# A change to a kernel

A Trainium2 kernel in raw Bass. Each change is traced through the code before it is run; then its result is given, and at the end why.

## The inputs

From the reference program:

~~~python
D_MODEL = 2048
BATCH = 1
SEQ = 256
DEPTH = 1
N_BRANCHES = 3
POOL_WINDOWS = (2, 4, 8, 16)
N_POOL_GROUPS = 4
POOL_DIM = D_MODEL // 2
POOL_GROUP_DIM = POOL_DIM // N_POOL_GROUPS
CONV_DIM = D_MODEL // 2
CONV_WIDTH = 3
N_HEADS = 8
HEAD_DIM = 128
N_KV_HEADS = 2
GROUP = N_HEADS // N_KV_HEADS
ATTN_DIM = N_HEADS * HEAD_DIM
IDX_HEADS = 16
IDX_DIM = 64
TOPK_MAX = 256
Q_BLOCK = 128
NUM_BUCKETS = 32
MAX_EXACT = NUM_BUCKETS // 2
MAX_DISTANCE = 128
BRANCH_DIM = D_MODEL // 2
MLP_HIDDEN = 4 * D_MODEL
NORM_EPS = 1e-6
IN_SPLITS = (POOL_DIM, CONV_DIM, CONV_DIM, CONV_DIM, ATTN_DIM, N_KV_HEADS * HEAD_DIM,
             N_KV_HEADS * HEAD_DIM, IDX_HEADS * IDX_DIM, IDX_DIM, IDX_HEADS)
IN_WIDTH = sum(IN_SPLITS)
CTX_LEN = 256
GRID_W = 64
ATT_W = (3 * D_MODEL) // 4
N_Q_HEADS = ATT_W // HEAD_DIM
N_KV_HEADS_2 = 4
Q_PER_KV = N_Q_HEADS // N_KV_HEADS_2
KV_W = N_KV_HEADS_2 * HEAD_DIM
FNET_W = D_MODEL // 4
N_FNET_GROUPS = 4
FNET_GROUP = FNET_W // N_FNET_GROUPS
def setup_inputs(seed=0):
    out = dict(first_inputs(seed))
    for name, value in second_inputs(seed + 1).items():
        if name != "x":
            out[name + "_2"] = value
    return out
def setup_inputs(seed=0):
    import zlib
    import numpy as np
    out = dict(_drawn_inputs(seed))
    spreads = {}
    factors = {'ctx_2': 5.758,
     'b_ada_2': 8.0,
     'norm_g_2': 8.0,
     'q_norm_g_2': 8.0,
     'k_norm_g_2': 8.0,
     'final_g_2': 5.563}
    for name, (base, spread) in spreads.items():
        noise = np.random.default_rng([zlib.crc32(name.encode()), seed]).standard_normal(out[name].shape)
        drawn = base * np.exp(spread * noise) if base else spread * noise
        out[name] = __import__('jax').numpy.asarray(drawn.astype(out[name].dtype))
    for name, factor in factors.items():
        out[name] = (out[name] * factor).astype(out[name].dtype)
    return out
~~~

## The kernel

This version passes the check below. Parts that the changes do not touch are left out, as marked.

~~~python
import math
from collections import defaultdict
from contextlib import ExitStack
import numpy as np
import concourse.bass as bass
from concourse import mybir
from concourse.alu_op_type import AluOpType as ALU
ACT = mybir.ActivationFunctionType
AX = mybir.AxisListType.X
F32 = mybir.dt.float32
F32R = mybir.dt.float32r
D = 2048
# ... lines 13 to 45 left out
RELEASES = {"copy": 2, "kk": 2, "vw": 2, "pool": 2, "cu": 2, "cc": 2, "cb": 2, "gate": 4, "br": 2, "wo": 2, "up": 2, "dn": 2,
# ... lines 47 to 55 left out
        self.sem, self.n = sem, 0
# ... lines 57 to 59 left out
def job_list(a):
# ... lines 61 to 64 left out
    jobs = [Job("qi0", "W", "x0", w_in, blk(5632), "copy", fresh=True),
            Job("qi1", "W", "x0", w_in, blk(6144), "copy"),
            Job("kk", "W", "x0", w_in, [(5120, 256), (6656, 64), (6656, 64)], "kk"),
            Job("vw", "T", "x0", w_in, [(5376, 256), (6720, 16)], "vw"),
# ... lines 69 to 74 left out
    jobs += [Job("q0", "W", "x0", w_in, blk(4096), "copy"), Job("q1", "W", "x0", w_in, blk(4608), "copy")]
# ... lines 76 to 80 left out
    jobs += [Job("kc", "T", "ctx", w_in2, blk(1536), "qk", ("kc", 0), fresh=True)]
# ... lines 82 to 84 left out
    jobs += [Job("vc", "T", "ctx", w_in2, blk(2048), "v", "vc"),
# ... lines 86 to 92 left out
             Job("zb", "W", "x2", w_in2, blk(4608), "silu", 12),
# ... lines 94 to 99 left out
    def pa(c):
        return [Job(f"pa{c}", "W", "att", a["w_proj_a_2"][0], blk(512 * c), "pa", c, nkt=12, fresh=c == 0)]
    jobs += g2(0) + g2(1) + pa(0) + pa(1) + g2(2) + pa(2) + g2(3) + pa(3)
    jobs += [Job(f"o2{c}", "T", "mg", a["w_out_2"][0], blk(512 * c), "o2", c, fresh=c == 0) for c in range(4)]
    return jobs
def program(nc, a, out, scratch_e, scratch_x):
    ctx = ExitStack()
    with ctx:
        ctx.enter_context(nc.allow_low_precision("float32 values are kept in two exact float32r parts"))
        jobs = job_list(a)
        chunks, of, given = [], {}, [0, 0]
        for i, j in enumerate(jobs):
            of[j.name] = j
            j.pair, j.first = i % 2, len(chunks)
            chunks += [(j, k) for k in range(0, j.nkt, KC)]
            j.end = len(chunks)
            j.before = given[j.pair]
            given[j.pair] += RELEASES[j.ep]
            j.after = given[j.pair]
        NQ = len(chunks)
        ends = {j.end - 1: j for j in jobs}
        ada_after = defaultdict(list)
        n = 0
# ... lines 123 to 129 stand in the diff
        ada_at = {}
        for q in range(NQ):
            loads.append(("w", q))
            for i in ada_after[q]:
                ada_at[i] = q
                loads.append(("ada", i))
        pe_at, act_at, dve_at = defaultdict(list), defaultdict(list), defaultdict(list)
        def side(table, q, part, *arg):
            table[q].append((part, arg))
        side(pe_at, 5, "vectors_b")
        side(dve_at, 6, "vectors_b", 0)
        side(act_at, 6, "vectors_b")
        side(dve_at, 7, "vectors_b", 1)
        for q in range(5):
            side(pe_at, q, "turn_x", q + 3)
            side(act_at, q, "turn_x", q + 3)
            side(dve_at, q, "turn_x", q + 3)
        side(pe_at, 7, "bias_row")
# ... lines 148 to 162 stand in the diff
            side(dve_at, q + 3, "pool_low", g)
        for b in range(2):
            for c in range(4):
                side(dve_at, of[f"cc{b}"].end + 1 + c, "conv_taps", b, c)
        for i in range(4):
            q = of["q1"].end + 2 + 10 * i
            for h in (2 * i, 2 * i + 1):
                side(pe_at, q, "scores1", h)
# ... lines 171 to 181 stand in the diff
                side(dve_at, ada_at[8 * j + 7] - 2 + f, "ada_quarters", j, f)
# ... lines 183 to 189 stand in the diff
            side(dve_at, of["wo3"].end + tt, "x1_add", tt)
            q = of["wo3"].end + 1 + tt
            side(act_at, q, "x1_square", tt)
            side(dve_at, q, "row_var", 2, tt)
            side(dve_at, q + 1, "row_norm", 2, tt)
            q = of["dn33"].end + 1 + tt
            side(dve_at, q, "mlp_add", tt)
            q = of["dn33"].end + 2 + tt
# ... lines 198 to 217 stand in the diff
            for h in (2 * i, 2 * i + 1):
                side(pe_at, q, "scores2", h)
                side(dve_at, q + 1, "softmax2_max", h)
                side(act_at, q + 1, "softmax2_exp", h)
                side(dve_at, q + 1, "softmax2_scale", h)
                side(pe_at, q + 3, "turn2", h)
                side(act_at, q + 4, "turn2", h)
                side(pe_at, q + 6, "values2", h)
# ... lines 226 to 237 stand in the diff
        def sb(name, shape, dt=F32):
            size = 4 * int(np.prod(shape[1:]))
            t = at(name, shape, top[0], dt)
            top[0] += (size + 31) // 32 * 32
            return t
        raw = [sb(f"raw{i}", [128, KC, 512]) for i in range(NRAW)]
        def line(shift):
            top[0] += (shift - top[0]) % 256
            return top[0]
        def split_buffers(name, stand):
            w = {"T": [], "W": []}
            for i in range(NSPL):
                o = line(64)
                for mode, shift in (("T", 0), ("W", stand)):
                    w[mode].append(at(f"{name}{mode}{i}", [128, KC, 512], o + shift, F32R))
                top[0] = o + stand + 4 * KC * 512
            return w
        whi, wlo = split_buffers("whi", 64), split_buffers("wlo", 192)
        op0_at = line(64)
        op0h, op0l = sb("op0h", [128, 16, 256], F32R), sb("op0l", [128, 16, 256], F32R)
        op1_at = line(64)
        op1h, op1l = sb("op1h", [128, 16, 256], F32R), sb("op1l", [128, 16, 256], F32R)
# ... lines 260 to 304 left out
        vc = bg("vc", [128, 2, 512], 4)
        X = bg("X", [128, 2, 2048], 8)
        macc = bg("macc", [128, 2, 2048], 24)
        hch, hcl = bg("hch", [128, 16, 256], 40, F32R), bg("hcl", [128, 16, 256], 56, F32R)
        g1b = bg("g1b", [128, 2048], 0)
        ctxs = at("ctxs", [128, 2, 2048], op0_at)
# ... lines 311 to 324 left out
        gbc = bg("gbc", [128, 2048], 0)
        X2 = bg("X2", [128, 2, 2048], 8)
# ... lines 327 to 343 left out
            return ps[:, :].rearrange("p (k t) -> p k t", k=2)
        def sem(name):
            return ctx.enter_context(nc.semaphore("s_" + name))
        s_raw = [sem(f"raw{i}") for i in range(NRAW)]
        s_hi, s_lo, s_pe = sem("chunk_high"), sem("chunk_low"), sem("chunk_done")
        s_pair = [sem("pair0_read"), sem("pair1_read")]
        s_ada, s_adam, s_adav, s_a5 = sem("ada_block"), [sem("gate_summed0"), sem("gate_summed1")], sem("gate_added"), sem("gate_bias")
        s_adaq, s_adaf = sem("ada_quarters"), sem("ada_folded")
        s_acol = sem("ada_columns")
        s_dve = sem("dve_step")
        s_const = sem("pool_constants")
        s_x = [sem("x_rows0"), sem("x_rows1")]
        s_va, s_vb, s_ident = sem("vectors_a"), sem("vectors_b"), sem("ident")
        s_vst, s_vat, s_vsu, s_vbt, s_csig, s_csil = sem("va_turned"), sem("vat"), sem("vb_turned"), sem("vbt"), sem("c_sigmoid"), sem("c_silu")
        s_cm, s_gqk, s_oneh, s_relb, s_pm, s_pw = sem("cm"), sem("gqk"), sem("oneh"), sem("rel_bias"), sem("recip"), sem("pw")
        s_sumsq, s_var, s_rstd, s_rows = sem("row_squares"), sem("variance"), sem("rstd"), sem("rows_normed")
        s_x0n, s_o2first = sem("x0_rows_normed"), sem("o2_first_rows")
        s_turn, s_turned, s_oper = sem("x_turned"), sem("x_scaled"), sem("x_operand")
        s_skew, s_erow, s_erow_v, s_erow_w, s_bt = sem("bias_copies"), sem("bias_row"), sem("bias_row_read"), sem("bias_row_stored"), sem("bias_table")
        s_idx, s_idxr, s_idxs, s_mk = sem("index_dots"), sem("index_relu"), sem("index_sum"), sem("mask")
        s_v1 = sem("v1")
        s_winr, s_pwm, s_psc, s_phi, s_plo = sem("pool_window"), sem("pool_weight"), sem("pool_scaled"), sem("pool_high"), sem("pool_operand")
        s_cy, s_chi, s_clo = sem("conv_taps"), sem("conv_high"), sem("conv_operand")
# ... lines 367 to 373 stand in the diff
        s_gained, s_dnsq, s_x2 = sem("gain_used"), sem("down_square"), sem("x2_rows")
        s_xw, s_xr2 = sem("x2_stored"), sem("x2_again")
        s_rope, s_fft = sem("rope_tables"), sem("fft_tables")
        s_qksq, s_qks, s_rot, s_qkt, s_qkr = sem("qk_square"), sem("qk_scaled"), sem("qk_rotated"), sem("qk_turned"), sem("qk_ready")
        s_sig = sem("z_sigmoid")
        s_sc2, s_max2, s_exp2, s_p2, s_tr2, s_trr2, s_av2, s_atv, s_ahi, s_att = (
            sem("scores2"), sem("max2"), sem("exp2"), sem("prob2"), sem("prob2_turned"), sem("prob2_read"), sem("values2"), sem("att_gated"),
            sem("att_high"), sem("att_operand"))
        s_ft, s_ftr, s_fd, s_fv, s_fhi, s_four = (
            sem("fourier_t"), sem("fourier_t_read"), sem("fourier_d"), sem("four_gated"), sem("four_high"), sem("four_operand"))
        s_mgv, s_mghi, s_mg = sem("mg_value"), sem("mg_high"), sem("mg_operand")
        s_fgb, s_o2v, s_o2sq, s_o2g, s_fin, s_fina = (
            sem("final_gain"), sem("x3_rows"), sem("x3_square"), sem("x3_gained"), sem("out_rows0"), sem("out_rows1"))
        s_out = [sem(f"out{i}") for i in range(4)]
        norms = [("x0", 0), ("x0", 1), ("ctx", 0), ("ctx", 1), ("mixed", 0), ("mixed", 1), ("x1", 0), ("x1", 1), ("kc", 0), ("kc", 1),
                 ("mlp", 0), ("mlp", 1), ("x2", 0), ("x2", 1), ("k", 0), ("k", 1), ("qq0", 0), ("qq0", 1), ("qq1", 0), ("qq1", 1),
                 ("qq2", 0), ("qq2", 1), ("x3", 0), ("x3", 1)]
        norm_no = {v: i + 1 for i, v in enumerate(norms)}
        QK = ("kc", "k", "qq0", "qq1", "qq2")
        SILU = ("za0", "za1", "zb", "za2")
        ROWS = ("x0", "ctx", "x1", "x2")
        def norm_col(name, tt):
            w = 4 if name in QK else 1
# ... lines 397 to 400 left out
        def _(sp):
# ... lines 402 to 406 left out
            sp.dma_start(vst[0:64, :], a["norm_gains"].rearrange("l g (r c) -> (l g r) c", c=128)).then_inc(s_va, 16)
            sp.dma_start(vst[64:112, :], a["b_gate"].rearrange("l g (r c) -> (l g r) c", c=128)).then_inc(s_va, 16)
            for i, (kind, m) in enumerate(loads):
                if i == 4:
# ... lines 411 to 416 left out
                    sp.dma_start(vsu[82:114, :], a["b_ada_2"][:, 0:4096].rearrange("l (r c) -> (l r) c", c=128)).then_inc(s_vb, 16)
# ... lines 418 to 432 left out
                    sp.dma_start(raw[i % NRAW][:, :, :], wa[:, k:k + KC, 512 * j:512 * j + 512]).then_inc(s_raw[i % NRAW], 16)
            rows = out[0].rearrange("(t p) n -> p t n", p=128)
            for i, (tt, c0, c1) in enumerate(((0, 1536, 2048), (0, 0, 1536), (1, 1024, 2048), (1, 0, 1024))):
                if i == 3:
                    sp.wait_ge(s_fina, 1)
                else:
                    sp.wait_ge(s_fin, (1, 2, 4)[i])
                sp.dma_start(rows[:, tt, c0:c1], X2[:, tt, c0:c1]).then_inc(s_out[i], 16)
            for i in range(4):
                sp.wait_ge(s_out[i], 16)
        landed, fills = {}, [0] * NRAW
        for i, (kind, m) in enumerate(loads):
            fills[i % NRAW] += 16 * (len(chunks[m][0].cols) if kind == "w" else 1)
            landed[kind, m] = (i % NRAW, fills[i % NRAW])
        @block.gpsimd
        def _(pool):
            def rstd(name, tt):
                r = norm_no[name, tt]
                dst = norm_col(name, tt)[1]
                pool.wait_ge(s_var, r)
                pool.tensor_tensor(dst, dst, mhalf[:, 0:dst.shape[-1]], ALU.pow).then_inc(s_rstd, 1)
            def ada_sum(j):
# ... lines 455 to 461 stand in the diff
            pool.wait_ge(s_const, 1)
            rstd("x0", 0)
            rstd("x0", 1)
            pool.wait_ge(s_raw[0], 16)
            pool.dma_start(oneh[0:32, :], a["k_onehot"]).then_inc(s_oneh, 16)
            pool.dma_start(cm[:, :, :], a["k_cm"].rearrange("p (t s) -> p t s", t=2)).then_inc(s_cm, 16)
            pool.dma_start(gqk[:, 0, :], a["q_norm_g_2"].partition_broadcast(128).rearrange("p a n -> p (a n)")).then_inc(s_gqk, 16)
            pool.dma_start(gqk[:, 1, :], a["k_norm_g_2"].partition_broadcast(128).rearrange("p a n -> p (a n)")).then_inc(s_gqk, 16)
            pool.dma_start(recip[:, :], a["k_recip"]).then_inc(s_pm, 16)
            pool.dma_start(a5[0:32, 0:8], a["rel_bias"]).then_inc(s_relb, 16)
            pool.wait_ge(s_sumsq, 2)
            pool.dma_start(pw[:, :, :, :], a["pool_w"].rearrange("l g (c p) d -> p (l g) c d", p=128)).then_inc(s_pw, 16)
            pool.wait_ge(s_erow_v, 1)
            pool.dma_start(bass.AP(scratch_e.tensor, 8 * SKEW, [[384, 8], [1, 384]]), erow[0:8, :]).then_inc(s_erow_w, 16)
            pool.wait_ge(s_pe, of["pool1"].first)
            pool.wait_ge(s_erow_w, 16)
            pool.dma_start(bass.AP(scratch_e.tensor, 0, [[SKEW, 8], [513, 128], [1, 384]]),
                           bass.AP(scratch_e.tensor, 8 * SKEW, [[384, 8], [0, 128], [1, 384]])).then_inc(s_skew, 16)
# ... lines 480 to 492 stand in the diff
            rstd("x1", 1)
            rstd("kc", 0)
            rstd("kc", 1)
            pool.wait_ge(s_acol, 1)
            for c in range(4):
                if c >= 2:
                    pool.wait_ge(s_gained, c - 1)
                else:
                    pool.wait_ge(s_pe, of["dn23"].end)
                src = a["norm_gains"][0, 3:4, 512 * c:512 * c + 512].partition_broadcast(128).rearrange("p a n -> p (a n)")
                pool.dma_start(tmp[c % 2][:, :], src).then_inc(s_gain[c % 2], 16)
            rstd("mlp", 0)
            rstd("mlp", 1)
            pool.wait_ge(s_x2, 2)
            pool.dma_start(scratch_x.rearrange("(t p) n -> p t n", p=128), X[:, :, :]).then_inc(s_xw, 16)
            rstd("x2", 0)
            rstd("x2", 1)
            pool.wait_ge(s_pe, of["vc"].end)
            pool.dma_start(rct[:, :, :], a["k_rc"].rearrange("p (t n) -> p t n", t=2)).then_inc(s_rope, 16)
            pool.dma_start(rst[:, :, :], a["k_rs"].rearrange("p (t n) -> p t n", t=2)).then_inc(s_rope, 16)
            pool.dma_start(cst[:, :, :], a["k_cs"].rearrange("p (t n) -> p t n", t=2)).then_inc(s_fft, 16)
            pool.dma_start(cdt[:, :, :], a["k_cd"].rearrange("p (t n) -> p t n", t=2)).then_inc(s_fft, 16)
# ... lines 515 to 527 stand in the diff
            rstd("x3", 0)
            rstd("x3", 1)
        @block.tensor
        def _(pe):
            def turn_x(u):
                s, kp = u // 8, u % 8
                src = (x0, ctxs, macc, macc)[s]
                ps = bank[4 + u % 4]
                if s == 0:
                    if kp == 3:
                        pe.wait_ge(s_vat, 1)
                    pe.wait_ge(s_x0n, kp // 2 + 2)
                elif kp == 0:
                    pe.wait_ge(s_rows, 2 * s)
                if kp >= 4:
                    pe.wait_ge(s_turned, u - 3)
                elif kp == 0 and s == 1:
                    pe.wait_ge(s_ya, 8)
                    pe.wait_ge(s_acol, 1)
                elif s == 2:
                    pe.wait_ge(s_turned, u - 3)
                elif kp == 0 and s == 3:
                    pe.wait_ge(s_qkr, 2)
# ... lines 551 to 592 left out
            def scores1(h):
                ps = bank[4 + h % 2]
                if h == 0:
                    pe.wait_ge(s_pair[of["q0"].pair], of["q0"].after)
                    pe.wait_ge(s_pair[of["q1"].pair], of["q1"].after)
                    pe.wait_ge(s_idxr, 12)
                if h >= 2:
                    pe.wait_ge(s_ya, h - 1)
                pe.matmul(ps[:, 0:128], qb[:, h, 0:128], kt1[:, h // 4, 0:128], start=True, stop=True)
                pe.matmul(ps[:, 128:384], qb[:, h, 128:256], kt1[:, h // 4, 0:256], start=True, stop=True).then_inc(s_sc1, 1)
            def turn1(h):
# ... lines 604 to 608 left out
            def values1(h):
# ... lines 610 to 615 left out
            def turn_qk(s, tt):
# ... lines 617 to 658 left out
            def values2(h):
                e, kv = h % 2, h // 3
                ps = bank[4 + 2 * e]
                for tt in range(2):
                    p = tmp[2 * e + tt]
                    pe.wait_ge(s_trr2, 2 * h + tt + 1)
                    for st in range(4):
                        vv = vx if st < 2 else vc
                        mm = pe.matmul(ps[:, 128 * tt:128 * tt + 128], vv[:, st % 2, 128 * kv:128 * kv + 128], p[:, 128 * st:128 * st + 128],
                                       start=st == 0, stop=st == 3)
                mm.then_inc(s_av2, 1)
# ... lines 670 to 680 left out
            def fourier_d(g):
# ... lines 682 to 687 left out
            parts = {"turn_x": turn_x, "vectors_b": vectors_b, "bias_row": bias_row, "ada_fold": ada_fold, "index_dots": index_dots, "pool_weight": pool_weight,
                     "scores1": scores1, "turn1": turn1, "values1": values1, "turn_x": turn_x,
                     "turn_qk": turn_qk, "scores2": scores2, "turn2": turn2, "values2": values2, "fourier_t": fourier_t, "fourier_d": fourier_d}
            def operand_wait(job, k):
# ... lines 692 to 697 left out
                elif job.x == "ya":
                    pe.wait_ge(s_ya, k + 2)
                elif job.x == "mix":
                    pe.wait_ge(s_mix, k // 2 + 1)
# ... lines 702 to 709 left out
            def chunk(q, tts=(0, 1)):
# ... lines 711 to 719 left out
                for kk in range(KC):
                    ka, first, last = job.kt0 + k + kk, k + kk == 0, k + kk == job.nkt - 1
                    if job.mode == "T":
                        for tt in tts:
                            o = banks[tt][:, 0:job.n]
                            th, tl = xh[:, ka, 128 * tt:128 * tt + 128], xl[:, ka, 128 * tt:128 * tt + 128]
                            pe.matmul(o, th, h[:, kk, 0:job.n], start=first, stop=False, skip_group_check=True)
                            pe.matmul(o, th, l[:, kk, 0:job.n], start=False, stop=False, skip_group_check=True)
                            mm = pe.matmul(o, tl, h[:, kk, 0:job.n], start=False, stop=last, skip_group_check=True)
                    else:
                        for m in range(job.n // 128):
                            o = banks[m // 2][:, 256 * (m % 2):256 * (m % 2) + 256]
                            wh, wl = h[:, kk, 128 * m:128 * m + 128], l[:, kk, 128 * m:128 * m + 128]
                            pe.matmul(o, wh, xh[:, ka, :], start=first and m % 2 == 0, stop=False, skip_group_check=True)
                            pe.matmul(o, wh, xl[:, ka, :], start=False, stop=False, skip_group_check=True)
                            mm = pe.matmul(o, wl, xh[:, ka, :], start=False, stop=last, skip_group_check=True)
                if 1 in tts:
                    mm.then_inc(s_pe, 1)
                elif q == NQ - 1:
                    mm.then_inc(s_o2first, 1)
            pe.wait_ge(s_ident, 16)
            pe.wait_ge(s_va, 32)
            pe.transpose(bank[7][:, 0:112], vst[0:112, :], ident[0:112, 0:112]).then_inc(s_vst, 1)
            turn_x(0)
            turn_x(1)
            turn_x(2)
            assert not any(pe_at[q] for q in range(NQ - NSPL, NQ))
            for q in range(NQ - NSPL):
                for name, arg in pe_at[q]:
                    parts[name](*arg)
                chunk(q)
            for tt in range(2):
                for q in range(NQ - NSPL, NQ):
                    chunk(q, (tt,))
        @block.scalar
        def _(act):
            def high(q):
                job, k = chunks[q]
                i, v = landed["w", q]
                act.wait_ge(s_raw[i], v)
                if q >= NSPL:
                    act.wait_ge(s_pe, q - NSPL + 1)
                act.activation(whi[job.mode][q % NSPL][:, :, 0:job.n], raw[i][:, :, 0:job.n], ACT.Copy).then_inc(s_hi, 1)
# ... lines 763 to 771 stand in the diff
                act.wait_ge(s_x1, tt + 1)
                square(X, macc[:, tt, :], "x1", tt)
            def x2_square(tt):
                act.wait_ge(s_x2, tt + 1)
                square(X, macc[:, tt, :], "x2", tt)
            def turn_x(u):
                s, kp = u // 8, u % 8
                ps, tm = bank[4 + u % 4], tmp[2 + u % 2]
                act.wait_ge(s_turn, u + 1)
                if kp >= 2:
                    act.wait_ge(s_oper, u - 1)
                if u == 8:
                    act.wait_ge(s_acol, 1)
                elif u == 24:
                    act.wait_ge(s_dnsq, 8)
                for j in range(2):
                    kt = 2 * kp + j
                    scale = (vat[:, kt:kt + 1], acol[:, kt, 1:2], vat[:, 32 + kt:33 + kt], acol[:, kt, 0:1])[s]
                    bias = (0.0, abt[:, kt, 1:2], 0.0, abt[:, kt, 0:1])[s]
                    i = act.activation(tm[:, 256 * j:256 * j + 256], ps[:, 256 * j:256 * j + 256], ACT.Identity, bias=bias, scale=scale)
                i.then_inc(s_turned, 1)
            def vectors_b():
                act.wait_ge(s_vbt, 1)
# ... lines 795 to 816 left out
            def turn1(h):
                act.wait_ge(s_tr1, h + 1)
                act.activation(tmp[3 + 2 * (h % 2)][:, 0:384], bank[4 + h % 2][:, 0:384], ACT.Copy).then_inc(s_trr1, 1)
            def values1(h):
# ... lines 821 to 831 left out
            def turn_qk(s, tt):
# ... lines 833 to 837 left out
            def softmax2_exp(h):
                e = h % 2
                for tt in range(2):
                    st = col(f"a2_{h}{tt}", 4)
                    act.wait_ge(s_max2, 2 * h + tt + 1)
                    if h >= 2 and tt == 0:
                        act.wait_ge(s_av2, h - 1)
# ... lines 845 to 861 left out
            def fourier_d(g):
                act.wait_ge(s_fv, g + 1)
                act.activation(op1h[:, 12 + g, :], tmp[5][:, 0:256], ACT.Copy).then_inc(s_fhi, 1)
            parts = {"vectors_b": vectors_b, "ctx_square": ctx_square, "x1_square": x1_square, "x2_square": x2_square, "turn_x": turn_x, "index_relu": index_relu,
                     "pool_scale": pool_scale, "softmax1_exp": softmax1_exp,
                     "turn1": turn1, "values1": values1, "scale_qk": scale_qk, "turn_qk": turn_qk, "softmax2_exp": softmax2_exp, "turn2": turn2,
                     "values2": values2, "fourier_t": fourier_t, "fourier_d": fourier_d}
            def ep_copy(job, b0, b1):
                c = {"qi0": 0, "qi1": 4, "q0": 0, "q1": 4}[job.name]
                if job.name == "q0":
# ... lines 872 to 907 left out
            def ep_br(job, b0, b1):
# ... lines 909 to 911 left out
                if c == 0:
                    act.wait_ge(s_pe, of["b13"].end)
# ... lines 914 to 922 left out
            def ep_up(job, b0, b1):
# ... lines 924 to 933 left out
                for i in range(2):
                    u, k = 8 * blk + 2 * c + i, 4 * c + 2 * i
                    if u == 0:
                        act.wait_ge(s_pe, of["wo3"].end)
                    elif c == 0 and i == 0:
                        act.wait_ge(s_pe, of[f"dn{blk - 1}3"].end)
# ... lines 940 to 968 left out
            def ep_v(job, b0, b1):
                dst = {"vc": vc, "vx": vx, "ub": ub}[job.arg]
# ... lines 971 to 990 left out
            def ep_pa(job, b0, b1):
                c = job.arg
                for i in range(2):
                    k = 4 * c + 2 * i
                    if k == 0:
                        act.wait_ge(s_av2, 12)
# ... lines 997 to 999 left out
            def ep_o2(job, b0, b1):
                c = job.arg
                for tt in range(2):
                    act.wait_ge(s_o2v, 2 * c + tt + 1)
                    act.activation(tmp[2 * (c % 2) + tt][:, :], X2[:, tt, 512 * c:512 * c + 512], ACT.Square,
                                   accum_out=ss_all[:, 2, tt, c:c + 1]).then_inc(s_o2sq, 1)
                if c == 3:
                    act.wait_ge(s_rstd, norm_no["x3", 1])
                    act.wait_ge(s_o2g, 6)
                    x = X2[:, 1, 0:1024]
                    act.activation(x, x, ACT.Copy, scale=norm_col("x3", 1)[1]).then_inc(s_fina, 1)
            eps = {"copy": ep_copy, "kk": ep_kk, "vw": ep_vw, "pool": ep_pool, "cu": ep_cu, "cb": ep_cb, "gate": ep_gate, "br": ep_br,
# ... lines 1012 to 1017 left out
            for i in range(3):
# ... lines 1019 to 1021 left out
                turn_x(i)
            for q in range(NQ):
                for name, arg in act_at[q]:
                    parts[name](*arg)
                if q + AHEAD < NQ:
                    high(q + AHEAD)
                if q in ends and ends[q].ep in eps:
                    if q < NQ - 1:
                        act.wait_ge(s_pe, q + 1)
                    eps[ends[q].ep](ends[q], *pair_of(ends[q]))
        @block.vector
        def _(v):
# ... lines 1034 to 1040 left out
            def ada(i):
# ... lines 1042 to 1045 left out
                if k0 == 0 and j == 8:
                    v.wait_ge(s_av2, 12)
                elif k0 == 0 and j == 9:
                    v.wait_ge(s_av2, 12)
# ... lines 1050 to 1075 left out
            def row_norm(s, tt):
                src, dst = ((x0, x0), (ctxs, ctxs), (X, macc), (X, macc))[s]
                v.wait_ge(s_rstd, norm_no[ROWS[s], tt])
                v.tensor_scalar(dst[:, tt, :], src[:, tt, :], norm_col(ROWS[s], tt)[1], None, ALU.mult).then_inc(s_rows, 1)
            def turn_x(u):
                s, k = u // 8, 2 * (u % 8)
                h, l, x = (op0h, hch)[s == 1][:, k:k + 2, :], (op0l, hcl)[s == 1][:, k:k + 2, :], half(tmp[2 + u % 2])
                if u == 8:
                    v.wait_ge(s_pe, of["b23"].end)
# ... lines 1085 to 1099 left out
            def index_sum(u):
                tt, par, i = units[u]
                nh, nk = (2, 256) if tt else (4, 128)
                s, first = sc[:, tt, 0:nk], u in (0, 8)
                if u == 0:
                    v.wait_ge(s_erow_w, 16)
                    v.wait_ge(s_pair[of["vw"].pair], of["vw"].after)
                v.wait_ge(s_idxr, u + 1)
                for j in range(nh):
# ... lines 1109 to 1112 left out
                    elif not first:
                        v.wait_ge(s_idxs, u)
                    if first and j == 0:
# ... lines 1116 to 1207 left out
            def values1(h):
                v.wait_ge(s_yhi, h + 1)
                v.tensor_tensor(yal[:, h, :], bank[4 + h % 2][:, 0:256], yah[:, h, :].bitcast(F32), ALU.subtract).then_inc(s_ya, 1)
# ... lines 1211 to 1216 left out
                              quart[:, 0, :, :].rearrange("p f b -> p (f b)").unsqueeze(1).broadcast_to([128, 4, 32])).then_inc(own.sem, own.up())
                v.wait_ge(own.sem, own.n)
            def ada_quarters(j, f):
                v.wait_ge(s_ada, 8 * j + 8)
                if j + f:
                    v.wait_ge(s_adaq, 2 * j + f)
                v.transpose(bank[6][:, :], tmp[f][:, :]).then_inc(own.sem, own.up())
                v.wait_ge(own.sem, own.n)
                v.tensor_reduce(quart[:, j, f, :], bank[6][:, :].rearrange("p (b i) -> p b i", i=32), AX, ALU.add).then_inc(s_adaq, 1)
            def ada_columns():
                x = tmp[0][:, 0:256].rearrange("p (j f m g) -> p j f m g", j=8, f=2, m=4)
                v.wait_ge(s_adaf, 1)
                v.tensor_tensor(tmp[0][:, 0:256].rearrange("p (n g) -> p n g", g=4), bank[6][:, 0:256].rearrange("p (n g) -> p n g", g=4),
                                quad[:, :].unsqueeze(1).broadcast_to([128, 64, 4]), ALU.mult).then_inc(own.sem, own.up())
                v.wait_ge(own.sem, own.n)
                for f in range(2):
                    v.tensor_reduce(abt[:, :, f].rearrange("p (j m) -> p j m", j=8), x[:, :, f, :, :], AX, ALU.add).then_inc(own.sem, own.up())
                v.wait_ge(own.sem, own.n)
                for f in range(2):
                    v.tensor_tensor(abt[:, :, f], abt[:, :, f], vbt[:, 82:114], ALU.add).then_inc(own.sem, own.up())
                v.wait_ge(own.sem, own.n)
                for f in range(2):
                    op = v.scalar_tensor_tensor(acol[:, :, f], abt[:, 16:32, f], 1.0, vbt[:, 32:48], ALU.add, ALU.mult)
# ... lines 1240 to 1246 stand in the diff
                v.wait_ge(s_rstd, norm_no["mlp", tt])
                v.wait_ge(s_gained, 4)
                v.scalar_tensor_tensor(X[:, tt, :], macc[:, tt, :], norm_col("mlp", tt)[1], X[:, tt, :], ALU.mult, ALU.add).then_inc(s_x2, 1)
            def rotate(s, tt):
                t1, t2 = rot[tt], rot[2 + tt]
                sv, dv, rv = (x.rearrange("p (a h f) -> p a h f", h=2, f=32) for x in (t1[:, :], t2[:, :], rst[:, tt, :]))
                if s == 1 and tt == 0:
                    v.wait_ge(s_rope, 32)
                v.wait_ge(s_qks, 2 * s + tt - 1)
                v.tensor_tensor(dv[:, :, 0, :], sv[:, :, 1, :], rv[:, :, 0, :], ALU.mult)
                v.tensor_tensor(dv[:, :, 1, :], sv[:, :, 0, :], rv[:, :, 1, :], ALU.mult).then_inc(own.sem, own.up())
                v.wait_ge(own.sem, own.n)
                v.tensor_tensor(t1[:, :], t1[:, :], rct[:, tt, :], ALU.mult).then_inc(own.sem, own.up())
                v.wait_ge(own.sem, own.n)
                v.tensor_tensor(t1[:, :], t1[:, :], t2[:, :], ALU.add).then_inc(s_rot, 1)
            def softmax2_max(h):
                for tt in range(2):
                    st = col(f"a2_{h}{tt}", 4)
                    v.wait_ge(s_sc2, 2 * h + tt + 1)
                    v.tensor_reduce(st[:, 0:1], bank[4 + 2 * (h % 2) + tt][:, :], AX, ALU.max).then_inc(own.sem, own.up())
                    v.wait_ge(own.sem, own.n)
                    v.tensor_scalar(st[:, 1:2], st[:, 0:1], -ATT_SCALE, None, ALU.mult).then_inc(s_max2, 1)
            def softmax2_scale(h):
# ... lines 1270 to 1275 left out
            def values2(h):
# ... lines 1277 to 1284 left out
                v.wait_ge(s_av2, h + 1)
# ... lines 1286 to 1288 left out
            def fourier_d(g):
                if g == 0:
                    v.wait_ge(s_pair[of["zb"].pair], of["zb"].after)
# ... lines 1292 to 1298 left out
            parts = {"vectors_b": vectors_b, "bias_row": bias_row, "index_sum": index_sum, "top_rounds": top_rounds, "pool_window": pool_window, "pool_low": pool_low, "conv_taps": conv_taps,
                     "softmax1_max": softmax1_max, "softmax1_scale": softmax1_scale, "values1": values1, "fold_map": fold_map, "ada_quarters": ada_quarters,
                     "ada_columns": ada_columns, "row_var": row_var, "row_norm": row_norm, "turn_x": turn_x, "x1_add": x1_add, "mlp_add": mlp_add,
                     "rotate": rotate, "softmax2_max": softmax2_max, "softmax2_scale": softmax2_scale, "values2": values2, "fourier_d": fourier_d}
            def ep_copy(job, b0, b1):
                c = {"qi0": 2, "qi1": 6, "q0": 2, "q1": 6}[job.name]
                if job.name == "q0":
# ... lines 1306 to 1329 left out
            def ep_br(job, b0, b1):
# ... lines 1331 to 1343 left out
                if n == 2:
                    for i in range(2):
                        k = 4 * c + 2 * i
                        v.wait_ge(s_mixh, 2 * c + i + 1)
                        v.tensor_tensor(op1l[:, k:k + 2, :], mx[:, k:k + 2, :], op1h[:, k:k + 2, :].bitcast(F32), ALU.subtract).then_inc(s_mix, 1)
            def ep_wo(job, b0, b1):
                c = job.arg
                if c == 0:
                    v.wait_ge(s_g1b, 16)
                for tt, b in ((0, b0), (1, b1)):
                    v.wait_ge(s_wosq, 2 * c + tt + 1)
                    v.tensor_tensor(macc[:, tt, 512 * c:512 * c + 512], b[:, :], g1b[:, 512 * c:512 * c + 512], ALU.mult).then_inc(s_pair[job.pair], 1)
# ... lines 1356 to 1406 left out
                for i, b in ((0, b0), (1, b1)):
                    z = zs[:, job.arg + 2 * i:job.arg + 2 * i + 2, :]
                    v.wait_ge(s_sig, 2 * n + i + 1)
                    v.tensor_tensor(z, half(b), z, ALU.mult).then_inc(s_pair[job.pair], 1)
            def ep_pb(job, b0, b1):
                c, gate = job.arg, of[f"gb{job.arg}"]
                v.wait_ge(s_pair[gate.pair], gate.after)
                for i, b in ((0, b0), (1, b1)):
                    g = gb[c % 2][:, 2 * i:2 * i + 2, :]
                    v.tensor_tensor(g, half(b), g, ALU.mult).then_inc(s_pair[job.pair], 1)
            def ep_pa(job, b0, b1):
                c, gate, other = job.arg, of[f"ga{job.arg}"], of[f"pb{job.arg}"]
                v.wait_ge(s_pair[gate.pair], gate.after)
                v.wait_ge(s_pair[other.pair], other.after)
                for i, b in ((0, b0), (1, b1)):
                    g, m = ga[c % 2][:, 2 * i:2 * i + 2, :], gb[c % 2][:, 2 * i:2 * i + 2, :]
                    v.tensor_tensor(g, half(b), g, ALU.mult).then_inc(s_pair[job.pair], 1)
                    v.wait_ge(s_pair[job.pair], job.before + i + 1)
                    v.tensor_tensor(g, m, g, ALU.add).then_inc(s_mgv, 1)
                for i in range(2):
                    k = 4 * c + 2 * i
                    v.wait_ge(s_mghi, 2 * c + i + 1)
                    v.tensor_tensor(mgl[:, k:k + 2, :], ga[c % 2][:, 2 * i:2 * i + 2, :], mgh[:, k:k + 2, :].bitcast(F32), ALU.subtract).then_inc(s_mg, 1)
# ... lines 1430 to 1436 stand in the diff
                    tm, x = tmp[2 * (c % 2) + tt], X2[:, tt, 512 * c:512 * c + 512]
                    if c >= 2:
                        v.wait_ge(s_o2sq, 2 * c + tt - 3)
                    v.tensor_tensor(tm[:, :], b[:, :], gbc[:, 512 * c:512 * c + 512], ALU.mult).then_inc(s_pair[job.pair], 1)
                    v.wait_ge(s_pair[job.pair], job.before + tt + 1)
                    v.tensor_tensor(x, x, tm[:, :], ALU.add).then_inc(s_o2v, 1)
                if c == 0:
                    v.wait_ge(s_fgb, 16)
                v.wait_ge(s_o2sq, 2 * c + 2)
                for tt in range(2):
                    x = X2[:, tt, 512 * c:512 * c + 512]
                    v.tensor_tensor(x, x, fgb[:, 512 * c:512 * c + 512], ALU.mult).then_inc(s_o2g, 1)
                if c == 2:
                    for tt in range(2):
                        v.tensor_reduce(norm_col("x3", tt)[0], ss_all[:, 2, tt, 0:3], AX, ALU.add).then_inc(own.sem, own.up())
                        v.wait_ge(own.sem, own.n)
                        v.tensor_scalar(norm_col("x3", tt)[0], norm_col("x3", tt)[0], D * EPS, None, ALU.add).then_inc(own.sem, own.up())
                        v.wait_ge(own.sem, own.n)
            def ep_o2_last(job, b0, b1):
                v.wait_ge(s_adav, 4)
                for tt, b in ((0, b0), (1, b1)):
                    tm, x = tmp[2 + tt], X2[:, tt, 1536:2048]
                    pre, rs = norm_col("x3", tt)
                    if tt == 0:
                        v.wait_ge(s_o2first, 1)
                    else:
                        v.wait_ge(s_pe, job.end)
                    v.wait_ge(s_o2sq, 3 + tt)
                    v.tensor_tensor(tm[:, :], b[:, :], gbc[:, 1536:2048], ALU.mult).then_inc(s_pair[job.pair], 1)
# ... lines 1466 to 1475 left out
                    if tt == 0:
                        v.tensor_scalar(X2[:, tt, 0:1536], X2[:, tt, 0:1536], rs, None, ALU.mult).then_inc(s_fin, 1)
                    else:
                        v.tensor_scalar(X2[:, tt, 1024:1536], X2[:, tt, 1024:1536], rs, None, ALU.mult).then_inc(s_fin, 1)
            eps = {"copy": ep_copy, "vw": ep_vw, "cc": ep_cc, "cb": ep_cb, "br": ep_br, "wo": ep_wo, "up": ep_up, "dn": ep_dn, "qk": ep_qk,
# ... lines 1481 to 1493 left out
            for i in range(3):
                low(i)
                turn_x(i)
# ... lines 1497 to 1499 left out
            for q in range(NQ):
                for name, arg in dve_at[q]:
                    parts[name](*arg)
                if q + AHEAD < NQ:
# ... lines 1504 to 1506 left out
                if q == NQ - 1:
                    ep_o2_last(ends[q], *pair_of(ends[q]))
                elif q in ends and ends[q].ep in eps:
                    v.wait_ge(s_pe, q + 1)
                    eps[ends[q].ep](ends[q], *pair_of(ends[q]))
_INS = ["x", "norm_gains", "w_in", "pool_w", "pool_scale", "conv_w", "rel_bias", "w_branch", "w_gate", "b_gate",
        "w_out", "w_up", "w_down", "c_2", "ctx_2", "c_ctx_2", "w_ada_2", "b_ada_2", "norm_g_2", "w_in_2",
        "q_norm_g_2", "k_norm_g_2", "w_proj_a_2", "w_proj_b_2", "w_out_2", "final_g_2"]
def kernel(**inputs):
# ... lines 1516 to 1526 left out
    sx = nc.dram_tensor("scratch_x", (256, D), F32).ap()
# ... lines 1528 to 1530 left out
~~~

## The check

Each version is built for the chip and then run in the instruction-level simulator with its race detector on. The run must end, and the outputs must be finite and agree with the reference within bounds. A version can fail by a data race, a semaphore race, a deadlock, NaN or inf, wrong values, a read of memory that it has not written, or a refusal by the build. The simulator fills memory that was never written with NaN and refuses most reads of bytes that still belong to an earlier tile.

## Change 1, to the kernel above

~~~diff
--- before.py
+++ after.py
@@ -123,7 +123,7 @@
         for q in (list(range(of["qi1"].first + 2, of["vw"].first, 3)) + list(range(of["pool0"].first, NQ, 3)))[:13] + list(range(of["q0"].first + 2, NQ, 3))[:51]:
             ada_after[q].append(n)
             n += 1
-        for q in list(range(of["ga1"].first + 1, NQ, 2))[:32]:
+        for q in list(range(of["ga1"].first + 3, NQ, 2))[:32]:
             ada_after[q].append(n)
             n += 1
         loads = []
@@ -148,15 +148,15 @@
         side(dve_at, 8, "bias_row")
         units = [(1, par, i) for par in range(2) for i in range(4)] + [(0, par, i) for par in range(2) for i in range(2)]
         for u in range(12):
-            q = of["vw"].end + 1 + 2 * u
+            q = of["vw"].end + 1 + 4 * (u // 2)
             side(pe_at, q, "index_dots", u)
             side(act_at, q + 1, "index_relu", u)
-            side(dve_at, q + 1, "index_sum", u)
+            side(dve_at, q + 1 + 2 * (u % 2), "index_sum", u)
         for tt in range(2):
             for r in range(4):
                 side(dve_at, of["vw"].end + 25 + 4 * tt + r, "top_rounds", tt, r)
         for g in range(4):
-            q = of[f"pool{g // 2}"].end + 1 + 3 * (g % 2)
+            q = of["vw"].end + 11 + 4 * g
             side(dve_at, q, "pool_window", g)
             side(pe_at, q + 2, "pool_weight", g)
             side(act_at, q + 3, "pool_scale", g)
@@ -171,11 +171,11 @@
                 side(dve_at, q + 1, "softmax1_max", h)
                 side(act_at, q + 1, "softmax1_exp", h)
                 side(dve_at, q + 2, "softmax1_scale", h)
-                side(pe_at, q + 4, "turn1", h)
-                side(act_at, q + 5, "turn1", h)
-                side(pe_at, q + 7, "values1", h)
-                side(act_at, q + 8, "values1", h)
-                side(dve_at, q + 8, "values1", h)
+                side(pe_at, q + 5, "turn1", h)
+                side(act_at, q + 6, "turn1", h)
+                side(pe_at, q + 8, "values1", h)
+                side(act_at, q + 9, "values1", h)
+                side(dve_at, q + 9, "values1", h)
         side(dve_at, 20, "fold_map")
         for j in range(8):
             for f in range(2):
@@ -183,7 +183,7 @@
         side(pe_at, ada_at[63] + 2, "ada_fold")
         side(dve_at, ada_at[63] + 3, "ada_columns")
         for tt in range(2):
-            q = of["b23"].end + tt
+            q = of["wo0"].first + 3 + 2 * tt
             side(act_at, q, "ctx_square", tt)
             side(dve_at, q, "row_var", 1, tt)
             side(dve_at, q + 1, "row_norm", 1, tt)
@@ -198,20 +198,19 @@
             side(act_at, q, "x2_square", tt)
             side(dve_at, q, "row_var", 3, tt)
             side(dve_at, q + 1, "row_norm", 3, tt)
-        for s, q0 in ((1, of["wo0"].first + 6), (2, of["kc"].first + 5), (3, of["vc"].first + 7)):
+        for s, q0, n in ((1, of["wo0"].first + 9, 1), (2, of["kc"].first + 6, 2), (3, of["vc"].first + 7, 2)):
             for i in range(8):
-                q = q0 + i // 2
-                side(pe_at, q, "turn_x", 8 * s + i)
-                side(act_at, q, "turn_x", 8 * s + i)
-                side(dve_at, q, "turn_x", 8 * s + i)
+                side(pe_at, q0 + i // 4 * (4 // n), "turn_x", 8 * s + i)
+                side(act_at, q0 + i // n, "turn_x", 8 * s + i)
+                side(dve_at, q0 + i // n, "turn_x", 8 * s + i)
         for s, name in enumerate(("kc", "k", "qq0", "qq1", "qq2")):
             q = of[name].end
             for tt in range(2):
                 side(act_at, q + tt, "scale_qk", s, tt)
                 if s:
                     side(dve_at, q + tt, "rotate", s, tt)
-                side(pe_at, q + (6 if s == 3 else 4) + tt, "turn_qk", s, tt)
-                side(act_at, q + (6 if s == 3 else 4) + tt, "turn_qk", s, tt)
+                side(pe_at, q + (7 if s == 3 else 5), "turn_qk", s, tt)
+                side(act_at, q + (7 if s == 3 else 5), "turn_qk", s, tt)
         heads2 = [of["za0"].first + 6, of["qq1"].first + 5, of["za1"].end, of["zb"].first + 1, of["ga0"].first + 3, of["ga0"].first + 10]
         for i in range(6):
             q = heads2[i]
@@ -226,12 +225,12 @@
                 side(dve_at, q + 7, "values2", h)
                 side(act_at, q + 7, "values2", h)
         for g in range(4):
-            q = of["zb"].end + 2 + 4 * g
+            q = of["zb"].end + 2 + 3 * g
             side(pe_at, q, "fourier_t", g)
             side(act_at, q + 1, "fourier_t", g)
-            side(pe_at, q + 2, "fourier_d", g)
-            side(dve_at, q + 3, "fourier_d", g)
-            side(act_at, q + 3, "fourier_d", g)
+            side(pe_at, q + 3, "fourier_d", g)
+            side(dve_at, q + 4, "fourier_d", g)
+            side(act_at, q + 4, "fourier_d", g)
         top = [(nc.sbuf_base + 63) // 64 * 64]
         def at(name, shape, off, dt=F32):
             return nc.alloc_sbuf_tensor_at(name, shape, dt, offset=off)
@@ -367,7 +366,7 @@
         s_sc1, s_max1, s_exp1, s_p1, s_tr1, s_trr1, s_av1, s_yhi, s_ya = (
             sem("scores1"), sem("max1"), sem("exp1"), sem("prob1"), sem("prob1_turned"), sem("prob1_read"), sem("values1"), sem("ya_high"), sem("ya_operand"))
         s_brm, s_mixv, s_mixh, s_mix = sem("branch_summed"), sem("mix_value"), sem("mix_high"), sem("mix_operand")
-        s_ctxin, s_xr, s_g1b = sem("ctx_rows"), sem("x_again"), sem("g1b")
+        s_ctxin, s_xr, s_g1b = [sem("ctx_rows0"), sem("ctx_rows1")], sem("x_again"), sem("g1b")
         s_wosq, s_x1 = sem("wout_square"), sem("x1_rows")
         s_hsq, s_hhi, s_hid = sem("hidden_square"), sem("hidden_high"), sem("hidden_operand")
         s_gain = [sem("gain0"), sem("gain1")]
@@ -455,7 +454,7 @@
                 g = gbc[:, 512 * (j - 8):512 * (j - 7)]
                 pool.wait_ge(s_ada, 8 * j + 8)
                 pool.partition_all_reduce(tmp[j % 2][:, :], tmp[j % 2][:, :], 128, bass.bass_isa.ReduceOp.add).then_inc(s_adam[j % 2], 1)
-                pool.wait_ge(s_a5, 16)
+                pool.wait_ge(s_a5, 32)
                 pool.wait_ge(s_adam[j % 2], 1 + (j - 8) // 2)
                 pool.tensor_tensor(g, g, tmp[j % 2][:, :], ALU.add).then_inc(s_adav, 1)
             pool.memset(mhalf[:, :], -0.5).then_inc(s_const, 1)
@@ -480,13 +479,18 @@
             pool.wait_ge(s_skew, 16)
             pool.wait_ge(s_pwm, 4)
             pool.dma_start(bt[:, :, :], bass.AP(scratch_e.tensor, 127, [[512, 128], [SKEW, 8], [1, 256]])).then_inc(s_bt, 16)
-            pool.wait_ge(s_pe, of["g23"].end)
-            pool.dma_start(ctxs[:, :, :], a["ctx_2"].rearrange("b (t p) n -> p (b t) n", p=128)).then_inc(s_ctxin, 16)
+            pool.wait_ge(s_ya, 8)
+            pool.dma_start(g1b[:, :], a["norm_gains"][0, 1:2, :].partition_broadcast(128).rearrange("p a n -> p (a n)")).then_inc(s_g1b, 16)
+            for i in range(4):
+                t, c = i // 2, 1024 * (i % 2)
+                pool.wait_ge(s_pe, of["g20"].first + 8 + 6 * i)
+                pool.dma_start(X[:, t, c:c + 1024], a["x"][0, 128 * t:128 * t + 128, c:c + 1024]).then_inc(s_xr, 16)
+            for i in range(4):
+                t, c = i // 2, 1024 * (i % 2)
+                pool.wait_ge(s_pe, of["g23"].end + 2 * i)
+                pool.dma_start(ctxs[:, t, c:c + 1024], a["ctx_2"][0, 128 * t:128 * t + 128, c:c + 1024]).then_inc(s_ctxin[t], 16)
             rstd("ctx", 0)
             rstd("ctx", 1)
-            pool.wait_ge(s_mix, 8)
-            pool.dma_start(g1b[:, :], a["norm_gains"][0, 1:2, :].partition_broadcast(128).rearrange("p a n -> p (a n)")).then_inc(s_g1b, 16)
-            pool.dma_start(X[:, :, :], a["x"].rearrange("b (t p) n -> p (b t) n", p=128)).then_inc(s_xr, 16)
             rstd("mixed", 0)
             rstd("mixed", 1)
             rstd("x1", 0)
@@ -515,13 +519,20 @@
             for name in ("k", "qq0", "qq1", "qq2"):
                 rstd(name, 0)
                 rstd(name, 1)
+            pool.wait_ge(s_av2, 12)
+            for i in range(2):
+                pool.wait_ge(s_pe, of["ga1"].first + 4 + 4 * i)
+                pool.dma_start(gbc[:, 1024 * i:1024 * i + 1024],
+                               a["b_ada_2"][0:1, 4096 + 1024 * i:5120 + 1024 * i].partition_broadcast(128).rearrange("p a n -> p (a n)")).then_inc(s_a5, 16)
+            ada_sum(8)
             pool.wait_ge(s_att, 12)
             pool.wait_ge(s_four, 4)
             pool.wait_ge(s_xw, 16)
-            pool.dma_start(X2[:, :, :], scratch_x.rearrange("(t p) n -> p t n", p=128)).then_inc(s_xr2, 16)
-            pool.wait_ge(s_av2, 12)
-            pool.dma_start(gbc[:, :], a["b_ada_2"][0:1, 4096:6144].partition_broadcast(128).rearrange("p a n -> p (a n)")).then_inc(s_a5, 16)
-            for j in range(8, 12):
+            for i in range(4):
+                t, c = i // 2, 1024 * (i % 2)
+                pool.wait_ge(s_pe, of["pa0"].first + 4 * i)
+                pool.dma_start(X2[:, t, c:c + 1024], scratch_x[128 * t:128 * t + 128, c:c + 1024]).then_inc(s_xr2, 16)
+            for j in range(9, 12):
                 ada_sum(j)
             pool.wait_ge(s_pe, of["pa3"].end)
             pool.dma_start(fgb[:, :], a["final_g_2"].partition_broadcast(128)).then_inc(s_fgb, 16)
@@ -763,9 +774,8 @@
             def square(src, junk, name, tt):
                 act.activation(junk, src[:, tt, :], ACT.Square, accum_out=norm_col(name, tt)[0]).then_inc(s_sumsq, 1)
             def ctx_square(tt):
-                if tt == 0:
-                    act.wait_ge(s_ctxin, 16)
-                else:
+                act.wait_ge(s_ctxin[tt], 32)
+                if tt:
                     act.wait_ge(s_sumsq, 3)
                 square(ctxs, ctxj[:, :], "ctx", tt)
             def x1_square(tt):
@@ -1240,7 +1250,7 @@
                 op.then_inc(s_acol, 1)
             def x1_add(tt):
                 if tt == 0:
-                    v.wait_ge(s_xr, 16)
+                    v.wait_ge(s_xr, 64)
                 v.wait_ge(s_rstd, norm_no["mixed", tt])
                 v.scalar_tensor_tensor(X[:, tt, :], macc[:, tt, :], norm_col("mixed", tt)[1], X[:, tt, :], ALU.mult, ALU.add).then_inc(s_x1, 1)
             def mlp_add(tt):
@@ -1430,7 +1440,7 @@
             def ep_o2(job, b0, b1):
                 c = job.arg
                 if c == 0:
-                    v.wait_ge(s_xr2, 16)
+                    v.wait_ge(s_xr2, 64)
                     v.wait_ge(s_adav, 4)
                 v.wait_ge(s_adav, 1 + c)
                 for tt, b in ((0, b0), (1, b1)):
~~~

### Trace

1. Hunks in order:
 - ada loads 64..95 start at `ga1.first + 3`.
 - `index_dots`/`index_relu` run in pairs. Pool windows go to `vw.end+11+4g`. `turn1`/`values1` run one chunk later.
 - `ctx_square`, `row_var` 1 and `row_norm` 1 go to `wo0.first+3+2*tt`.
 - `turn_x` for s=1,2,3: PE in groups of four, ACT/DVE one or two per chunk.
 - `turn_qk`: both tt in one chunk. Fourier: period 3, `fourier_d` at +3.
 - `s_ctxin` becomes two semaphores. `s_a5` wait 32.
 - Pool: g1b and X (four pieces) load before ctxs (four pieces).
 - Pool: gbc in two pieces and `ada_sum(8)` before X2 (four pieces). `s_xr`/`s_xr2` waits 64.

2. Chunk numbers. The ada blocks take 8 loads per 16 k-tiles, so KC is 2 and a 16-tile job has 8 chunks. qi0, qi1, kk, vw give `vw.end`=32. Assuming pool and conv jobs are eight in total, q0.first=96 and q1.end=112. With gate 8 and branch 4 chunks, twelve pairs give g20.first=208, g23.end=252, b23.end=wo0.first=256. The order in the omitted lines is not certain.

3. Can a DMA wait pass early? Two DMAs in flight on one semaphore make intermediate counts meaningless. The counts: X 4×16=64, waited at 64; X2 64 at 64; gbc 2×16=32 at 32; each ctx row 2×16=32 at `s_ctxin[tt]` 32. Every wait is the full total, which only all increments together reach.

4. Do the pieces cover the tensors? i=0..3 gives (t,c)=(0,0),(0,1024),(1,0),(1,1024), each 128×1024, on X, ctxs and X2. gbc: columns 0..1023 from 4096 and 1024..2047 from 5120, to 6144. Complete. ctx pieces 0,1 signal semaphore 0 and 2,3 signal 1, as `ctx_square(tt)` expects.

5. ctxs overlays op0h exactly (2·2048·4 = 16·256·4 = 16384 bytes). The first piece waits `s_pe >= g23.end`, the last gate read of x0. Later pieces wait for more. Safe.

6. Does the ctx load deadlock ACT or DVE? Pieces wait for s_pe 252, 254, 256, 258. `ctx_square(0)` is in ACT iteration 259 and needs 254; `ctx_square(1)` at 261 needs 258. `row_norm` at DVE 260 needs `rstd("ctx",0)`, issued after the piece at 258. PE's earlier chunks were fed by earlier iterations. `row_var` for ctx (259, 261) still precedes mixed, so `s_var` order holds.

7. g1b and X used to follow `s_mix >= 8`; now g1b follows `s_ya >= 8`, and X also s_pe 216, 222, 228, 234. `s_ya` 8 means every head's values1 has ended (DVE about 112+2+30+9=153), so q, k, v and bias of attention one are dead. s_pe 216 also puts b13 behind. Which stage-one buffer lies at bg 0..24 is left out. An overlap with mx or the branch accumulator would be a race; the printed lines do not show one.

8. Turn s=1, q0=265. PE: u=8..11 at 265, u=12..15 at 269. u=12 waits `s_turned` 9, from ACT u=8 at 265; u=15 waits 12, from ACT u=11 at 268. ACT u=12 at 269 waits `s_turn` 13, issued before chunk 269. ACT u waits `s_oper` u-1, supplied by DVE two earlier. `s_acol` comes from `ada_columns` at 248+3=251. Not circular.

9. Turn s=2, q0=kc.first+6. PE u=20..23 at kc.end: u=23 waits `s_turned` 20, ACT u=19 at kc.end-1, in the parts before that iteration's epilogue. ACT u=19 needs `s_oper` 18, DVE u=17 at kc.first+6. The next job's chunk k uses u=16+k, made at q0+k//2, before chunk q0+2+k. No cycle. `row_norm` x1 is at kc.first+2 and +3, earlier.

10. Turn s=3, q0=vc.end-1. The second PE group is at vc.end+1; u=31 waits `s_turned` 28, ACT u=27 at iteration vc.end. ACT gets there after `ep_v`, needing s_pe=vc.end, already signalled. Chunk vc.end needs u=24, made in the parts at vc.end-1 ahead of the epilogue. Closes as step 9 did.

11. Softmax one: values1 on DVE at q+9, next pair's scores1 at q+10 waiting `s_ya` h-1. Period 10 still fits, and bank 4+h%2 is guarded by that wait.

12. Index units: q=33,37,...,53. Sums at q+1 and q+3 reach 56; top_rounds start at 57, after them. DVE order stays u=0..11. Both dots precede both relus; a single shared bank would make PE wait for an ACT iteration one later, a danger only if that chunk q ended a job. 33,37,...,53 are not 39, 47 or 55. The guard lines inside `index_dots` are left out. Pool windows at 43, 47, 51, 55 follow pool0.end=40 and, for g≥2, pool1.end=48.

13. `turn_qk` at end+5: qq0's comes before scores2 at za0.first+6 if za0 follows qq0; qq1's at +7 precedes za1.end. Scaled rows are ready by end+1. The banks are left out.

14. Fourier: PE at 2, 5, 8, 11, 14 past zb.end. At 5 the list is d(0) then t(1); ACT at 6 has d(0) then t(1). d(g) needs ACT t(g) two chunks earlier. DVE d(3) at 15 is a part, before any epilogue there. Overlap with heads2[4] on banks 4..7 existed before; the guards are unseen.

15. Pool tail. gbc DMA waits `s_av2` 12, so vc at bg 4 is dead. `ada_sum(8)` needs `s_ada` 72, load 71 at ga1.first+17. DVE's j=8 waits `s_av2` 12, PE at ga0.first+16, before ga1 if g2(0) has 18 chunks. Then X2 keeps `s_att`, `s_four`, `s_xw`. j=9 to 11 follow near pa1.end; DVE's j=11 blocks start at ga1.first+51, so tmp reuse is not circular. The last ada load, at ga1.first+65, precedes o2's first chunk near +78; o2's epilogue, `ep_o2`, needs `s_adav`. All 32 loads fit before NQ.

16. Weighing: every wait on the newly split loads counts to a full total and every regrouped side part finds its producer earlier. The riskiest new access is the early X/g1b DMA; what supports it is `s_ya >= 8` with `s_pe >= g20.first + 8`, though the allocation is unseen. Next is the Fourier/head bank overlap. No fault follows from the printed lines; a pass is forecast, with a data race as the main alternative.

Verdict before the run: it passes the check (chance of passing: 72 in 100).

### Result

The version passed the check. It also gave the right result on a Trainium2 chip.

## Why change 1 passed

A near version failed with a semaphore race:

~~~text
SemaphoreRace: Activation (I-20072) waits for semaphore $177 s_ctx_rows >= 32, which can be met by Pool (I-1964) (incremented it to 16), Pool (I-1966) (incremented it to 32) and also by Pool (I-1968) (incremented it to 48), Pool (I-1970) (incremented it to 64): on hardware the wait may pass after either.
~~~

From that version to this one:

~~~diff
--- before.py
+++ after.py
@@ -367,5 +367,5 @@
             sem("scores1"), sem("max1"), sem("exp1"), sem("prob1"), sem("prob1_turned"), sem("prob1_read"), sem("values1"), sem("ya_high"), sem("ya_operand"))
         s_brm, s_mixv, s_mixh, s_mix = sem("branch_summed"), sem("mix_value"), sem("mix_high"), sem("mix_operand")
-        s_ctxin, s_xr, s_g1b = sem("ctx_rows"), sem("x_again"), sem("g1b")
+        s_ctxin, s_xr, s_g1b = [sem("ctx_rows0"), sem("ctx_rows1")], sem("x_again"), sem("g1b")
         s_wosq, s_x1 = sem("wout_square"), sem("x1_rows")
         s_hsq, s_hhi, s_hid = sem("hidden_square"), sem("hidden_high"), sem("hidden_operand")
@@ -489,5 +489,5 @@
                 t, c = i // 2, 1024 * (i % 2)
                 pool.wait_ge(s_pe, of["g23"].end + 2 * i)
-                pool.dma_start(ctxs[:, t, c:c + 1024], a["ctx_2"][0, 128 * t:128 * t + 128, c:c + 1024]).then_inc(s_ctxin, 16)
+                pool.dma_start(ctxs[:, t, c:c + 1024], a["ctx_2"][0, 128 * t:128 * t + 128, c:c + 1024]).then_inc(s_ctxin[t], 16)
             rstd("ctx", 0)
             rstd("ctx", 1)
@@ -775,5 +775,5 @@
                 act.activation(junk, src[:, tt, :], ACT.Square, accum_out=norm_col(name, tt)[0]).then_inc(s_sumsq, 1)
             def ctx_square(tt):
-                act.wait_ge(s_ctxin, 32 * tt + 32)
+                act.wait_ge(s_ctxin[tt], 32)
                 if tt:
                     act.wait_ge(s_sumsq, 3)
~~~

The easiest place to break was the context load, now four Pool DMAs that can be in flight together. The near version put all four on one `s_ctxin` and waited `32 * tt + 32`. Its message says the Activation wait for `>= 32` can be met by I-1964 and I-1966, and also by I-1968 and I-1970, which brought the count to 48 and 64. So `ctx_square(0)` could start on row block 0 before that block had landed.

The passing version uses `.then_inc(s_ctxin[t], 16)` and `act.wait_ge(s_ctxin[tt], 32)`. Each semaphore gets exactly two increments of 16, so 32 is reached only when both halves of that block are in.

The rule comes from the message. The Trainium skill's DMA page agrees: a DMA's engines finish independently, so with two DMAs sharing a semaphore an intermediate value does not tell which bytes have landed.

The other split loads also wait for their full totals: `s_xr` 64, `s_xr2` 64 and `s_a5` 32.

The `s_pe` waits between the pieces pace their issue. They do not order their completion.

The trace in hindsight. The forecast was right. Step 3 decided it: it counted every split load to its full total, including 32 on each `s_ctxin[tt]`. One detail is loose: step 1 puts `row_norm` 1 at `wo0.first+3+2*tt`, but it runs one chunk later, at `q + 1`, as step 6 has it.

Step 2 assumed the job order, and step 15 assumed 18 chunks in `g2(0)`. Steps 7, 12, 13 and 14 left bank guards or buffer placement open because the lines are left out.

The pass settles, for the simulator, the doubts about early `g1b` and `X` overwriting live buffers, the index and `turn_qk` banks, and the Fourier overlap with the last heads. The correct result on the chip agrees but does not by itself prove the absence of a race.

To carry over. When one DMA is split into pieces that share a semaphore, check that each wait counts every increment that is ordered neither after the wait nor after the increments it counts. A reader that is to wait for only some of the pieces, not for the full total, needs a semaphore of its own for them, unless the other pieces' increments are ordered after its wait or after the increments that it counts.
